# A change to a kernel

A Trainium2 kernel in Tile. Each change is traced through the code before it is run; then its result is given, and at the end why.

## The inputs

From the reference program:

~~~python
D_MODEL = 1024
BATCH = 1
SEQ = 512
DEPTH = 2
HEAD_DIM = 64
N_SLOTS = D_MODEL // HEAD_DIM
SB_HEADS = N_SLOTS // 2
SB_WIDTH = SB_HEADS * HEAD_DIM
DIFF_HEADS = N_SLOTS // 4
DIFF_VDIM = 2 * HEAD_DIM
DIFF_WIDTH = DIFF_HEADS * DIFF_VDIM
DIFF_QK_WIDTH = DIFF_HEADS * 2 * HEAD_DIM
EVEN_IN = 3 * SB_WIDTH + 2 * DIFF_QK_WIDTH + DIFF_WIDTH
DIL_HEADS = N_SLOTS
ODD_IN = 3 * DIL_HEADS * HEAD_DIM
DIL_BRANCHES = ((128, 1), (512, 4), (2048, 16))
W_MAX = 2048
Q_BLOCK = 128
NUM_BUCKETS = 32
MAX_DISTANCE = 128
D_FF = 4 * D_MODEL
PLE_DIM = 256
N_EVEN = (DEPTH + 1) // 2
N_ODD = DEPTH // 2
NORM_EPS = 1e-6
SUBLN_EPS = 1e-5
NEG = -1e30
kernel_name = "hybrid_stickbreak_diff_dilated_trunk"
_drawn_inputs = setup_inputs
def setup_inputs(seed: int = 0) -> dict:
    key = jax.random.key(seed)
    ks = jax.random.split(key, 24)
    nrm = jax.random.normal
    f32 = jnp.float32
    D = D_MODEL
    return {
        "x": nrm(ks[0], (BATCH, SEQ, D), f32),
        "p": nrm(ks[1], (DEPTH, BATCH, SEQ, PLE_DIM), f32),
        "t5_table": 0.5 * nrm(ks[2], (NUM_BUCKETS, N_SLOTS), f32),
        "w_in_even": nrm(ks[3], (N_EVEN, D, EVEN_IN), f32) * D ** -0.5,
        "w_out_even": nrm(ks[4], (N_EVEN, SB_WIDTH + DIFF_WIDTH, D), f32) * (SB_WIDTH + DIFF_WIDTH) ** -0.5,
        "lambda_q1": 0.1 * nrm(ks[5], (N_EVEN, HEAD_DIM), f32),
        "lambda_k1": 0.1 * nrm(ks[6], (N_EVEN, HEAD_DIM), f32),
        "lambda_q2": 0.1 * nrm(ks[7], (N_EVEN, HEAD_DIM), f32),
        "lambda_k2": 0.1 * nrm(ks[8], (N_EVEN, HEAD_DIM), f32),
        "subln_g": 1.0 + 0.02 * nrm(ks[9], (N_EVEN, DIFF_VDIM), f32),
        "w_in_odd": nrm(ks[10], (N_ODD, D, ODD_IN), f32) * D ** -0.5,
        "w_out_odd": nrm(ks[11], (N_ODD, DIL_HEADS * HEAD_DIM, D), f32) * (DIL_HEADS * HEAD_DIM) ** -0.5,
        "norm_mix_g": 1.0 + 0.02 * nrm(ks[12], (DEPTH, D), f32),
        "norm_mlp_g": 1.0 + 0.02 * nrm(ks[13], (DEPTH, D), f32),
        "w_mlp_up": nrm(ks[14], (DEPTH, D, D_FF), f32) * D ** -0.5,
        "w_mlp_down": nrm(ks[15], (DEPTH, D_FF, D), f32) * D_FF ** -0.5,
        "norm_ple_g": 1.0 + 0.02 * nrm(ks[16], (DEPTH, D), f32),
        "w_ple_gate": nrm(ks[17], (DEPTH, D, D), f32) * D ** -0.5,
        "w_ple_proj": nrm(ks[18], (DEPTH, PLE_DIM, D), f32) * PLE_DIM ** -0.5,
        "final_norm_g": 1.0 + 0.02 * nrm(ks[19], (D,), f32),
    }
def setup_inputs(seed=0):
    import zlib
    import numpy as np
    out = dict(_drawn_inputs(seed))
    spreads = {}
    factors = {'lambda_q1': 8.0,
     'lambda_k2': 2.956,
     'subln_g': 5.209,
     'norm_mix_g': 2.82,
     'norm_mlp_g': 2.744,
     'norm_ple_g': 8.0,
     'final_norm_g': 2.841}
    for name, (base, spread) in spreads.items():
        noise = np.random.default_rng([zlib.crc32(name.encode()), seed]).standard_normal(out[name].shape)
        drawn = base * np.exp(spread * noise) if base else spread * noise
        out[name] = __import__('jax').numpy.asarray(drawn.astype(out[name].dtype))
    for name, factor in factors.items():
        out[name] = (out[name] * factor).astype(out[name].dtype)
    return out
~~~

## The kernel

This version passes the check below.

~~~python
import math
from contextlib import ExitStack
import numpy as np
import concourse.bass as bass
import concourse.tile as tile
from concourse import mybir
from concourse.masks import make_identity
from concourse._compat import with_exitstack
F32 = mybir.dt.float32
F32R = mybir.dt.float32r
I32 = mybir.dt.int32
AF = mybir.ActivationFunctionType
ALU = mybir.AluOpType
AX = mybir.AxisListType
P = 128
D = 1024
S = 512
KT = D // P
QT = S // P
HD = 64
FF = 4 * D
PLE = 256
DEPTH = 2
NORM_EPS = 1e-6
SUBLN_EPS = 1e-5
LAMBDA_INIT = 0.8 - 0.6 * math.exp(-0.3 * 0)
BIG = 1e30
UL = 640
WARM = 16
PVLAG = 1
GROUPS = ((2, 3, 0, 1), (0, 1, 2, 3))
def _bucket(dist):
    n = np.maximum(dist, 0)
    nf = np.maximum(n, 1).astype(np.float32)
    large = 16 + (np.log(nf / np.float32(16)) / np.float32(math.log(8.0)) * np.float32(16)).astype(np.int32)
    return np.where(n < 16, n, np.minimum(large, 31))
def _consts():
    d = np.arange(UL) - P
    onehot = np.zeros((32, UL), np.float32)
    b = _bucket(d)
    onehot[b, np.arange(UL)] = 1.0
    offs = np.zeros((2, UL), np.float32)
    cnt = (
        ((d >= 0) & (d <= 128)).astype(np.int64)
        + ((d >= 0) & (d <= 512) & (d % 4 == 0))
        + ((d >= 0) & (d <= 2048) & (d % 16 == 0))
    )
    offs[0] = np.where(d >= 0, 0.0, BIG)
    offs[1] = np.where(cnt > 0, -np.log(np.maximum(cnt, 1)), BIG)
    return onehot, offs
@with_exitstack
def trunk(
    ctx: ExitStack,
    tc: tile.TileContext,
    xT, pT, gvec, t5_table, lambdas, w_in, w_outa, w_outb, w_up, w_down, w_gate, w_proj,
    final_norm_g, onehot, offs, out,
):
    nc = tc.nc
    uid = [0]
    def nm(s):
        uid[0] += 1
        return f"{s}_{uid[0]}"
    cpool = ctx.enter_context(tc.tile_pool(name="cpool", bufs=1))
    dpool = ctx.enter_context(tc.tile_pool(name="dpool", bufs=1, space=bass.MemoryType.DRAM))
    wpool = ctx.enter_context(tc.tile_pool(name="wpool", bufs=2))
    apool = ctx.enter_context(tc.tile_pool(name="apool", bufs=8))
    spool = ctx.enter_context(tc.tile_pool(name="spool", bufs=8))
    psum = ctx.enter_context(tc.tile_pool(name="psum", bufs=2, space=bass.MemoryType.PSUM))
    def const(shape, name, dtype=F32):
        return cpool.tile(shape, dtype, tag=name, name=name)
    T_BUFS = {"e": 4, "tmp": 1}
    def t2k(tag, pool=None):
        return (pool or spool).tile([P, S], F32, tag=tag, name=nm(tag), bufs=T_BUFS.get(tag, 2))
    def col(name="c"):
        return spool.tile([P, 1], F32, tag="col", name=nm(name), bufs=24)
    PS_BUFS = {"mm": 4, "sc": 2, "tp": 1, "pv": 1}
    def ps(tag):
        return psum.tile([P, S], F32, tag=tag, name=nm(tag), bufs=PS_BUFS[tag])
    wide = ["mm", "mm", "mm", "mm", "sc", "sc", "tp", "pv"]
    wide_i = [0]
    def ps_wide():
        t = ps(wide[wide_i[0] % 8])
        wide_i[0] += 1
        return t
    lo_eng = [nc.gpsimd]
    def wload(src):
        raw = wpool.tile([P, src.shape[-1]], F32, tag="raw", name=nm("raw"), bufs=2)
        nc.sync.dma_start(raw, src)
        return raw
    def wsplit(raw, i, nk, n, pool=None):
        bufs = 3 if pool is None else 4
        hi = (pool or wpool).tile([P, nk, n], F32R, tag="wh", name=nm("wh"), bufs=bufs)
        lo = (pool or wpool).tile([P, nk, n], F32R, tag="wl", name=nm("wl"), bufs=bufs)
        src = raw[:, i * nk * n:(i + 1) * nk * n].rearrange("p (k c) -> p k c", k=nk)
        nc.scalar.activation(hi, src, AF.Copy)
        lo_eng[0].tensor_tensor(lo, src, hi.bitcast(F32), op=ALU.subtract)
        return hi, lo
    def block(src, nk, n):
        raw = wload(src)
        return [wsplit(raw, i, nk, n) for i in range(src.shape[-1] // (nk * n))]
    def mm3(acc, lh, ll, rh, rl, start, stop):
        nc.tensor.matmul(acc, lh, rh, start=start, stop=False)
        nc.tensor.matmul(acc, lh, rl, start=False, stop=False)
        nc.tensor.matmul(acc, ll, rh, start=False, stop=stop)
    def lin(acc, wh, wl, ahl, k0, nk, start=True, stop=True):
        for k in range(nk):
            ah, al = ahl[k0 + k]
            mm3(acc, wh[:, k], wl[:, k], ah, al, start and k == 0, stop and k == nk - 1)
    def lin_units(accs, ws, ahl, k0, nk, outer):
        pairs = [(i, k) for k in range(nk) for i in range(len(accs))] if outer else \
            [(i, k) for i in range(len(accs)) for k in range(nk)]
        for i, k in pairs:
            ah, al = ahl[k0 + k]
            mm3(accs[i], ws[i][0][:, k], ws[i][1][:, k], ah, al, k == 0, k == nk - 1)
            yield 2.0
    def run(units):
        for _ in units:
            pass
    def interleave(units, total, steps):
        spent, at = 0.0, 0
        for cost in units:
            spent += cost
            while at < len(steps) and at * total < spent * len(steps):
                steps[at]()
                at += 1
        for step in steps[at:]:
            step()
    def split_tile(src, scale=None, bufs=8):
        hi = apool.tile([P, S], F32R, tag="hi", name=nm("hi"), bufs=bufs)
        lo = apool.tile([P, S], F32R, tag="lo", name=nm("lo"), bufs=bufs)
        if scale is None:
            nc.scalar.activation(hi, src, AF.Copy)
            nc.vector.tensor_tensor(lo, src, hi.bitcast(F32), op=ALU.subtract)
        else:
            nc.scalar.activation(hi, src, AF.Copy, scale=scale)
            nc.vector.scalar_tensor_tensor(lo, src, scale, hi.bitcast(F32), op0=ALU.mult, op1=ALU.subtract)
        return hi, lo
    ident = const([P, P], "ident")
    make_identity(nc, ident)
    ones_d = const([P, P], "ones_d")
    nc.vector.memset(ones_d, 1.0 / D)
    eps_n = const([P, 1], "eps_n")
    nc.vector.memset(eps_n, NORM_EPS)
    eps_s = const([P, 1], "eps_s")
    nc.vector.memset(eps_s, SUBLN_EPS)
    sbmask = const([P, P], "sbmask")
    nc.gpsimd.memset(sbmask, 0.0)
    nc.gpsimd.affine_select(
        out=sbmask, in_=sbmask, compare_op=ALU.is_gt, fill=-BIG, base=0,
        pattern=[[-1, P]], channel_multiplier=1,
    )
    def rsqrt(y, t, mean, eps, eps_t, scale=1.0, tables=None):
        ln = nc.scalar.activation(y, mean, AF.Ln, bias=eps_t, scale=scale)
        if tables is not None:
            order(ln.ins, tables)
        nc.scalar.activation(y, y, AF.Exp, scale=-0.5)
        nc.vector.tensor_tensor(t, y, y, op=ALU.mult)
        nc.vector.scalar_tensor_tensor(t, mean, eps / scale, t, op0=ALU.add, op1=ALU.mult)
        nc.vector.scalar_tensor_tensor(y, t, 3.0 / scale, y, op0=ALU.subtract, op1=ALU.mult)
    def use_tables(after):
        ins = nc.scalar.preload_act_table_set("natural_log_exp_and_others").ins
        for a in after:
            order(ins, a)
        return ins
    def order(later, earlier):
        tc.add_manual_dep(
            later, earlier.name,
            mybir.DependencyInfo(mybir.DependencyClass.NoSync, mybir.DependencyReason.DATA),
            reason="activation tables")
    class Norm:
        def __init__(self, kind, layer):
            self.kind, self.layer, self.hl, self.acc = kind, layer, {}, None
        def done(self, k, stats=True):
            self.hl[k] = split_tile(h[k], gcol(self.kind, self.layer, k))
            if stats:
                self.stats(k)
        def stats(self, k):
            if self.acc is None:
                self.acc = t2k("rstd")
                nc.scalar.activation(self.acc, h[k], AF.Square)
            else:
                sq = t2k("e")
                nc.scalar.activation(sq, h[k], AF.Square)
                nc.vector.tensor_tensor(self.acc, self.acc, sq, op=ALU.add)
        def finish(self, tables=None):
            mp = ps("tp")
            nc.tensor.matmul(mp, ones_d, self.acc, start=True, stop=True)
            rsqrt(self.acc, t2k("e"), mp, NORM_EPS, eps_n, tables=tables)
            return self.acc
        def parts(self):
            return [self.hl[k] for k in range(KT)]
    def newton(y, x, t):
        nc.vector.tensor_tensor(t, y, y, op=ALU.mult)
        nc.vector.scalar_tensor_tensor(t, t, -0.5, x, op0=ALU.mult, op1=ALU.mult)
        nc.vector.scalar_tensor_tensor(y, t, 1.5, y, op0=ALU.add, op1=ALU.mult)
    def rsqrt_cols(dst, x, t):
        nc.vector.tensor_scalar(dst.bitcast(I32), x.bitcast(I32), 1, None, op0=ALU.arith_shift_right)
        nc.vector.tensor_scalar(
            dst.bitcast(I32), dst.bitcast(I32), -1, 0x5F3759DF, op0=ALU.mult, op1=ALU.add)
        for _ in range(3):
            newton(dst, x, t)
    def tok_cols(rstd):
        rp = ps("tp")
        for t in range(QT):
            nc.tensor.transpose(rp[:, t * P:(t + 1) * P], rstd[:, t * P:(t + 1) * P], ident)
        rc = spool.tile([P, QT], F32, tag="rcol", name=nm("rcol"), bufs=2)
        nc.vector.tensor_scalar(rc, rp.rearrange("p (t c) -> p t c", c=P)[:, :, 0], -0.5, None, op0=ALU.mult)
        return rc
    h = [const([P, S], f"h{k}") for k in range(KT)]
    gcols = const([P, 49], "gcols")
    gsub = const([P, 1], "gsub")
    neglam = const([P, 1], "neglam")
    def gcol(kind, layer, k):
        j = 16 * kind + 8 * layer + k
        return gcols[:, j:j + 1]
    nc.scalar.preload_act_table_set("natural_log_exp_and_others")
    warm = ps("mm")
    for _ in range(WARM):
        nc.tensor.matmul(warm[:, 0:P], ident, ident, start=True, stop=True)
    norm = Norm(0, 0)
    raw0 = wpool.tile([P, 2 * KT * P], F32, tag="raw", name=nm("raw"), bufs=2)
    nc.sync.dma_start(gcols, gvec)
    for k in range(KT):
        nc.sync.dma_start(h[k], xT[k])
        if k in (0, 3):
            half = slice(0, KT * P) if k == 0 else slice(KT * P, 2 * KT * P)
            nc.sync.dma_start(raw0[:, half], w_in[0, 0, :, half])
    blk0 = []
    for k in range(KT):
        norm.done(k, stats=False)
        if k in (0, 3):
            lo_eng[0] = nc.vector
            blk0.append(wsplit(raw0, len(blk0), KT, P))
            lo_eng[0] = nc.gpsimd
    for k in range(KT):
        norm.stats(k)
    urow = dpool.tile([2, 16, UL], F32, tag="urow", name="urow")
    def prepare():
        a, b, c, d = (t2k("e") for _ in range(4))
        lamt = t2k("tmp")[:, 0:4 * HD].rearrange("p (j c) -> p j c", j=4)
        nc.sync.dma_start(d[0:32, 384:400], t5_table)
        nc.sync.dma_start(a[0:32], onehot[:, 0:512])
        nc.sync.dma_start(d[0:32, 0:128], onehot[:, 512:640])
        for l, m in enumerate((b, c)):
            nc.sync.dma_start(m[0:16], bass.AP(tensor=offs.tensor, offset=offs.offset + l * UL, ap=[[0, 16], [1, 512]]))
        nc.sync.dma_start(
            d[0:16, 128:384].rearrange("p (l c) -> p l c", l=2),
            bass.AP(tensor=offs.tensor, offset=offs.offset + 512, ap=[[0, 16], [UL, 2], [1, 128]]))
        nc.sync.dma_start(lamt, bass.AP(tensor=lambdas.tensor, offset=lambdas.offset, ap=[[0, P], [HD, 4], [1, HD]]))
        for c0, src, offm in ((0, a[0:32], (b[0:16], c[0:16])),
                              (512, d[0:32, 0:128], (d[0:16, 128:256], d[0:16, 256:384]))):
            up = ps("sc")[0:16, 0:src.shape[-1]]
            nc.tensor.matmul(up, d[0:32, 384:400], src, start=True, stop=True)
            for l in range(2):
                nc.vector.scalar_tensor_tensor(offm[l], up, -1.0, offm[l], op0=ALU.mult, op1=ALU.add)
                nc.sync.dma_start(urow[l, :, c0:c0 + src.shape[-1]], offm[l])
        nc.vector.tensor_tensor(lamt[:, 0:2, :], lamt[:, 0:2, :], lamt[:, 2:4, :], op=ALU.mult)
        lsum = const([P, 2], "lsum")
        nc.vector.reduce_sum(lsum, lamt[:, 0:2, :], axis=AX.X)
        nc.scalar.activation(lsum, lsum, AF.Exp)
        nc.vector.tensor_tensor(neglam, lsum[:, 1:2], lsum[:, 0:1], op=ALU.subtract)
        nc.vector.tensor_scalar(neglam, neglam, -LAMBDA_INIT, None, op0=ALU.add)
        nc.vector.tensor_scalar(gsub, gcols[:, 48:49], -0.5 * (D // P) * (1.0 - LAMBDA_INIT), None, op0=ALU.mult)
    def mixer(layer, norm, nxt):
        st = ExitStack()
        mpool = st.enter_context(tc.tile_pool(name=f"mpool{layer}", bufs=2))
        NSLOT = 13
        pth = [mpool.tile([P, NSLOT, P], F32R, tag=f"pth{i}", name=nm("pth"), bufs=1) for i in range(2)]
        ptl = [mpool.tile([P, NSLOT, P], F32R, tag=f"ptl{i}", name=nm("ptl"), bufs=1) for i in range(2)]
        for t in pth + ptl:
            nc.gpsimd.memset(t[:, 11, :].bitcast(F32), 0.0)
        pt_i = [0]
        ahl = norm.parts()
        stat = {}
        def statistics():
            stat["rstd"] = norm.finish(use_tables(sig_tail) if layer else None)
            stat["rcol"] = tok_cols(stat["rstd"])
        nblk = [0]
        def next_block():
            nblk[0] += 1
            return w_in[layer, nblk[0] - 1]
        first = []
        oT = [mpool.tile([P, S], F32, tag=f"o{k}", name=nm("o"), bufs=1) for k in range(KT)]
        def project(g, cur):
            kind = "dil" if layer else ("sb" if g < 2 else "diff")
            start = not first
            first.append(g)
            v = mpool.tile([P, QT, 512], F32R, tag="v", name=nm("v"), bufs=2)
            def values():
                raw = wload(next_block())
                accs = [ps_wide() if start else ps("mm") for _ in range(QT)]
                for half in range(2):
                    wh, wl = wsplit(raw, half, 4, 256)
                    for t in range(QT):
                        for k in range(4):
                            ah, al = ahl[4 * half + k]
                            tk = slice(t * P, (t + 1) * P)
                            mm3(accs[t][:, 0:256], ah[:, tk], al[:, tk], wh[:, k], wl[:, k],
                                half == 0 and k == 0, half == 1 and k == 3)
                            yield 1.0
                        if half == 1:
                            evacuate_values(t, accs[t])
            def evacuate_values(t, acc):
                sc = stat["rcol"][:, t:t + 1]
                if kind == "diff":
                    src = acc[:, 0:256]
                    vh, vl = v[:, t, 0:256], v[:, t, 256:512]
                else:
                    src = acc[:, 0:256].rearrange("p (a c) -> p a c", a=4)
                    vv = v[:, t, :].rearrange("p (a b c) -> p a b c", a=4, b=2)
                    vh, vl = vv[:, :, 0, :], vv[:, :, 1, :]
                nc.scalar.activation(vh, src, AF.Copy, scale=sc)
                nc.vector.scalar_tensor_tensor(vl, src, sc, vh.bitcast(F32), op0=ALU.mult, op1=ALU.subtract)
            heads = []
            def queries_keys():
                qscale = -0.5 * HD ** -0.5 if kind == "sb" else 0.5 * HD ** -0.5
                qk = []
                for isq in (True, False):
                    src = next_block()
                    blk = blk0 if isq and start and not layer else block(src, KT, P)
                    accs = [ps_wide() if start else ps("mm") for _ in range(2)]
                    if start:
                        yield from lin_units(accs, blk, ahl, 0, KT, True)
                        if isq:
                            statistics()
                        for i, acc in enumerate(accs):
                            evacuate(isq, i, acc, qk, qscale)
                    else:
                        for i, acc in enumerate(accs):
                            yield from lin_units([acc], [blk[i]], ahl, 0, KT, False)
                            evacuate(isq, i, acc, qk, qscale)
            def evacuate(isq, i, acc, qk, qscale):
                rstd = stat["rstd"]
                f = t2k("tmp")
                if isq:
                    nc.vector.scalar_tensor_tensor(f, acc, qscale, rstd, op0=ALU.mult, op1=ALU.mult)
                    q1 = [mpool.tile([P, S], F32R, tag="q1", name=nm("q1"), bufs=6) for _ in range(2)]
                    q2 = [mpool.tile([P, S], F32R, tag="q2", name=nm("q2"), bufs=6) for _ in range(2)]
                    for s in range(2):
                        a = slice(64 * s, 64 * s + 64)
                        b = slice(64 - 64 * s, 128 - 64 * s)
                        nc.scalar.activation(q1[s][a], f[a], AF.Copy)
                        nc.scalar.activation(q1[s][b], f[a], AF.Copy)
                        nc.vector.tensor_tensor(q2[s][a], f[a], q1[s][a].bitcast(F32), op=ALU.subtract)
                        nc.vector.tensor_tensor(q2[s][b], f[a], q1[s][a].bitcast(F32), op=ALU.subtract)
                    qk.append((q1, q2))
                else:
                    nc.vector.scalar_tensor_tensor(f, acc, -0.5, rstd, op0=ALU.mult, op1=ALU.mult)
                    kk = [mpool.tile([P, S], F32R, tag="kk", name=nm("kk"), bufs=6) for _ in range(2)]
                    for s in range(2):
                        a = slice(64 * s, 64 * s + 64)
                        b = slice(64 - 64 * s, 128 - 64 * s)
                        nc.scalar.activation(kk[s][a], f[a], AF.Copy)
                        nc.vector.tensor_tensor(kk[s][b], f[a], kk[s][a].bitcast(F32), op=ALU.subtract)
                    for s in range(2):
                        heads.append((qk[i][0][s], qk[i][1][s], kk[s]))
            cur.extend((g, kind, v, heads))
            if start:
                wide_i[0] = 0
                yield from queries_keys()
                yield from values()
            else:
                yield from values()
                yield from queries_keys()
        def scores(hd, i):
            q1, q2, kk = hd
            n = max(256, P * (i + 1))
            sp = ps("sc")
            qs = slice(i * P, (i + 1) * P)
            nc.tensor.matmul(sp[:, 0:n], q1[:, qs], kk[:, 0:n], start=True, stop=False)
            nc.tensor.matmul(sp[:, 0:n], q2[:, qs], kk[:, 0:n], start=False, stop=True)
            return sp
        def load_bias(slot):
            bt = mpool.tile([P, S], F32, tag="bias", name=nm("bias"), bufs=2)
            src = bass.AP(tensor=urow.tensor, offset=urow.offset + (layer * 16 + slot) * UL + 1, ap=[[1, P], [1, S]])
            nc.sync.dma_start(bt, src)
            return bt
        def soft(hd, bt, i):
            n = P * (i + 1)
            sp = scores(hd, i)
            e = t2k("e")
            mn, s, r = col("mn"), col("s"), col("r")
            nc.vector.tensor_tensor_reduce(
                e[:, 0:n], sp[:, 0:n], bt[:, 0:n][:, ::-1], op0=ALU.add, op1=ALU.min,
                scale=1.0, scalar=3e38, accum_out=mn)
            nc.scalar.activation(e[:, 0:n], e[:, 0:n], AF.Exp, scale=-1.0, bias=mn, accum_out=s)
            nc.vector.reciprocal(r, s)
            return e, r
        def transpose_in(e, i, pt):
            n = P * (i + 1)
            tp = ps("tp")
            for j in range(i + 1):
                nc.tensor.transpose(tp[:, j * P:(j + 1) * P], e[:, j * P:(j + 1) * P], ident)
            src = tp[:, 0:n].rearrange("p (j c) -> p j c", c=P)
            dh = pth[pt][:, i:i + 3 * i + 1:3, :]
            dl = ptl[pt][:, i:i + 3 * i + 1:3, :]
            nc.scalar.activation(dh, src, AF.Copy)
            nc.vector.tensor_tensor(dl, src, dh.bitcast(F32), op=ALU.subtract)
        def pv(parts):
            op = ps("pv")
            nmm = len(parts) * QT
            c = 0
            for j in range(QT):
                s0, q0 = (11, 256) if j == 3 else (4 * j, P * j)
                for stat, pt in parts:
                    mov = pt[:, s0:3 * j + 4, :].rearrange("p a b -> p (a b)")
                    nc.tensor.matmul(op[:, q0:S], stat(j), mov, start=c == 0, stop=c == nmm - 1)
                    c += 1
            return op
        def attend(g, kind, v, heads):
            LAG = 2
            nh = 2 if kind == "diff" else 4
            pts = [(pt_i[0] + x) % 2 for x in range(nh)]
            pt_i[0] += nh
            bias, ready = {}, {}
            def weights(x, i):
                n = P * (i + 1)
                if kind == "diff":
                    if i == 0:
                        slot = 8 + 2 * (2 * (g - 2) + x)
                        bias[x] = [load_bias(slot + m) for m in range(2)]
                    e0, r0 = soft(heads[2 * x], bias[x][0], i)
                    e1, r1 = soft(heads[2 * x + 1], bias[x][1], i)
                    nc.vector.tensor_scalar(e1[:, 0:n], e1[:, 0:n], r1, neglam, op0=ALU.mult, op1=ALU.mult)
                    nc.vector.scalar_tensor_tensor(
                        e0[:, 0:n], e0[:, 0:n], r0, e1[:, 0:n], op0=ALU.mult, op1=ALU.add)
                    return e0
                if kind == "dil":
                    if i == 0:
                        bias[x] = load_bias(4 * g + x)
                    e, r = soft(heads[x], bias[x], i)
                    nc.vector.tensor_scalar(e[:, 0:n], e[:, 0:n], r, None, op0=ALU.mult)
                    return e
                sp = scores(heads[x], i)
                dg = slice(i * P, (i + 1) * P)
                nc.vector.tensor_tensor(sp[:, dg], sp[:, dg], sbmask, op=ALU.add)
                e = t2k("e")
                kp = t2k("e")
                nc.scalar.activation(e[:, 0:n], sp[:, 0:n], AF.Sigmoid)
                sg = nc.scalar.activation(kp[:, 0:n], sp[:, 0:n], AF.Sigmoid, scale=-1.0)
                sig_tail[:] = [sg.ins]
                kr = kp[:, 0:n][:, ::-1]
                nc.vector.tensor_tensor_scan(kr, kr, kr, 1.0, op0=ALU.mult, op1=ALU.bypass)
                nc.vector.tensor_tensor(e[:, 0:n - 1], e[:, 0:n - 1], kp[:, 1:n], op=ALU.mult)
                return e
            def combine(x):
                hi, lo = pth[pts[x]], ptl[pts[x]]
                if kind == "diff":
                    vh = lambda j: v[:, j, P * x:P * x + P]
                    vl = lambda j: v[:, j, 256 + P * x:256 + P * x + P]
                    op = pv([(vh, hi), (vh, lo), (vl, hi)])
                    o = oT[2 * g + x]
                    nc.scalar.activation(o, op, AF.Copy)
                    return
                vs = lambda j: v[:, j, P * x:P * x + P]
                op = pv([(vs, hi), (vs, lo)])
                a = slice(64 * (x % 2), 64 * (x % 2) + 64)
                b = slice(64 - 64 * (x % 2), 128 - 64 * (x % 2))
                o = oT[2 * g + x // 2]
                nc.scalar.activation(o[a], op[b], AF.Copy)
                nc.vector.tensor_tensor(o[a], op[a], o[a], op=ALU.add)
            def subnorm(x):
                o = oT[2 * g + x]
                sq, rs = t2k("tmp2"), t2k("tmp2")
                nc.scalar.activation(sq, o, AF.Square)
                mp = ps("pv")
                nc.tensor.matmul(mp, ones_d, sq, start=True, stop=True)
                rsqrt(rs, sq, mp, SUBLN_EPS, eps_s, scale=float(D // P))
                nc.vector.scalar_tensor_tensor(o, o, gsub, rs, op0=ALU.mult, op1=ALU.mult)
            def step(n):
                if n < QT * nh:
                    ready[n] = weights(n // QT, n % QT)
                m = n - LAG
                if 0 <= m < QT * nh:
                    transpose_in(ready.pop(m), m % QT, pts[m // QT])
                m = n - LAG - PVLAG
                if m >= 0 and m % QT == QT - 1 and m // QT < nh:
                    combine(m // QT)
                    if kind == "diff":
                        subnorm(m // QT)
            return [(lambda n=n: step(n)) for n in range(QT * nh + LAG + PVLAG)]
        groups = GROUPS[layer]
        tiles = [2 * g + d for g in groups for d in range(2)]
        ohl = []
        def out_first():
            ohl.extend(split_tile(oT[k]) for k in tiles[0:6])
            for c in range(4):
                for i, ws in enumerate(block(w_outa[layer, c], 6, P)):
                    acc = ps("mm")
                    yield from lin_units([acc], [ws], ohl, 0, 6, False)
                    nc.vector.tensor_tensor(h[2 * c + i], h[2 * c + i], acc, op=ALU.add)
        cur = []
        run(project(groups[0], cur))
        if layer == 0:
            prepare()
        for g in groups[1:]:
            steps = attend(*cur)
            cur = []
            interleave(project(g, cur), 96.0, steps)
        interleave(out_first(), 96.0, attend(*cur))
        ohl += [split_tile(oT[k]) for k in tiles[6:8]]
        for c, (wh, wl) in enumerate(block(w_outb[layer], 2, 512)):
            for i in range(4):
                acc = ps_wide()
                cs = slice(i * P, (i + 1) * P)
                lin(acc, wh[:, :, cs], wl[:, :, cs], ohl, 6, 2)
                nc.vector.tensor_tensor(h[4 * c + i], h[4 * c + i], acc, op=ALU.add)
                nxt.done(4 * c + i)
        st.close()
    def mlp(layer, fpool, norm, nxt):
        ahl = norm.parts()
        rstd = None
        NCH = 4
        for ch in range(NCH):
            uhl = []
            for c in range(4):
                blk = block(w_up[layer, 4 * ch + c], KT, P)
                accs = [ps_wide() for _ in range(2)]
                run(lin_units(accs, blk, ahl, 0, KT, ch == 0 and c == 0))
                if rstd is None:
                    rstd = norm.finish(use_tables(sig_tail) if layer == 0 else None)
                for acc in accs:
                    u = t2k("u", fpool)
                    nc.vector.scalar_tensor_tensor(u, acc, 0.0, rstd, op0=ALU.max, op1=ALU.mult)
                    nc.scalar.activation(u, u, AF.Square, scale=0.5)
                    uh = fpool.tile([P, S], F32R, tag="uh", name=nm("uh"), bufs=12)
                    ul = fpool.tile([P, S], F32R, tag="ul", name=nm("ul"), bufs=12)
                    nc.scalar.activation(uh, u, AF.Copy)
                    nc.vector.tensor_tensor(ul, u, uh.bitcast(F32), op=ALU.subtract)
                    uhl.append((uh, ul))
            for c in range(4):
                blk = block(w_down[layer, 4 * ch + c], KT, P)
                for i in range(2):
                    acc = ps_wide()
                    lin(acc, blk[i][0], blk[i][1], uhl, 0, KT)
                    nc.vector.tensor_tensor(h[2 * c + i], h[2 * c + i], acc, op=ALU.add)
                    if ch == NCH - 1:
                        nxt.done(2 * c + i)
    def ple_input(layer, fpool):
        phl = []
        for k in range(2):
            pf = fpool.tile([P, S], F32, tag=f"pf{k}", name=nm("pf"), bufs=1)
            nc.sync.dma_start(pf, pT[layer, k])
            hi = fpool.tile([P, S], F32R, tag=f"ph{k}", name=nm("ph"), bufs=1)
            lo = fpool.tile([P, S], F32R, tag=f"pl{k}", name=nm("pl"), bufs=1)
            nc.scalar.activation(hi, pf, AF.Copy)
            nc.vector.tensor_tensor(lo, pf, hi.bitcast(F32), op=ALU.subtract)
            phl.append((hi, lo))
        return phl
    def ple_proj(layer, fpool):
        phl = ple_input(layer, fpool)
        pj = []
        for c, (wh, wl) in enumerate(block(w_proj[layer], 2, 512)):
            for i in range(4):
                acc = ps_wide()
                sl = slice(i * P, (i + 1) * P)
                for k in range(2):
                    if layer < DEPTH - 1:
                        mm3(acc, wh[:, k, sl], wl[:, k, sl], phl[k][0], phl[k][1], k == 0, k == 1)
                    else:
                        mm3(acc, phl[k][0][:, sl], phl[k][1][:, sl], wh[:, k], wl[:, k], k == 0, k == 1)
                t = fpool.tile([P, S], F32, tag=f"pj{4 * c + i}", name=nm("pj"), bufs=1)
                nc.scalar.activation(t, acc, AF.Copy)
                pj.append(t)
        return pj
    def ple_t(layer, fpool, pj, norm, nxt):
        ahl = norm.parts()
        for c in range(4):
            blk = block(w_gate[layer, c], KT, P)
            accs = [ps_wide() for _ in range(2)]
            run(lin_units(accs, blk, ahl, 0, KT, c == 0))
            if c == 0:
                rstd = norm.finish()
            for i, acc in enumerate(accs):
                k = 2 * c + i
                gt = t2k("gt", fpool)
                nc.vector.tensor_tensor(gt, acc, rstd, op=ALU.mult)
                sg = nc.scalar.activation(gt, gt, AF.Sigmoid, scale=-0.5)
                sig_tail[:] = [sg.ins]
                nc.vector.tensor_tensor(gt, gt, pj[k], op=ALU.mult)
                nc.vector.tensor_tensor(h[k], h[k], gt, op=ALU.add)
                nxt.done(k)
    def ple_final(layer, fpool, pj, norm):
        gb = fpool.tile([P, D], F32, tag="gb", name=nm("gb"), bufs=1)
        nc.sync.dma_start(gb, bass.AP(tensor=final_norm_g.tensor, offset=final_norm_g.offset, ap=[[0, P], [1, D]]))
        ahl = norm.parts()
        hk = []
        for t in range(QT):
            ht = fpool.tile([P, D], F32, tag=f"ht{t}", name=nm("ht"), bufs=1)
            for c in range(2):
                tp = ps("tp")
                for k in range(4):
                    nc.tensor.transpose(tp[:, k * P:(k + 1) * P], h[4 * c + k][:, t * P:(t + 1) * P], ident)
                nc.vector.tensor_copy(ht[:, 512 * c:512 * c + 512], tp)
            hk.append(ht)
        ssq = [fpool.tile([P, 3], F32, tag=f"ssq{t}", name=nm("ssq"), bufs=1) for t in range(QT)]
        done = []
        def finish(t, r, after=None):
            cp = nc.scalar.activation(hk[t][:, 0:512], hk[t][:, 0:512], AF.Copy, scale=r)
            nc.sync.dma_start(out[0, t * P:(t + 1) * P, 0:512], hk[t][:, 0:512])
            sc = nc.vector.scalar_tensor_tensor(
                hk[t][:, 512:1024], hk[t][:, 512:1024], r, gb[:, 512:1024], op0=ALU.mult, op1=ALU.mult)
            if after:
                order(cp.ins, after[0].ins)
                order(sc.ins, after[1].ins)
            nc.sync.dma_start(out[0, t * P:(t + 1) * P, 512:1024], hk[t][:, 512:1024])
        for c in range(2):
            gw = []
            for half in range(2):
                raw = wload(w_gate[layer, 2 * c + half])
                for b in range(2):
                    gw.append(wsplit(raw, b, 2, 512, pool=fpool))
            parts = [[(0, 512)]] * QT if c == 0 else [[(0, 512)]] * (QT - 1) + [[(0, 256), (256, 256)]]
            accs = [[ps_wide() for _ in pt] for pt in parts]
            def contract(t, b, i):
                tk = slice(t * P, (t + 1) * P)
                c0, n = parts[t][i]
                wh, wl = gw[b]
                for k in range(2):
                    ah, al = ahl[2 * b + k]
                    mm3(accs[t][i][:, 0:n], ah[:, tk], al[:, tk], wh[:, k, c0:c0 + n], wl[:, k, c0:c0 + n],
                        b == 0 and k == 0, b == 3 and k == 1)
            if c == 0:
                for b in range(4):
                    for t in range(QT):
                        contract(t, b, 0)
                    if b == 1:
                        rcol = tok_cols(norm.finish())
            for t in range(QT):
                last = c == 1 and t == QT - 1
                for i, (c0, n) in enumerate(parts[t]):
                    if c == 1:
                        for b in range(4):
                            contract(t, b, i)
                    gt = t2k("gt", fpool)[:, 0:n]
                    hs = hk[t][:, 512 * c + c0:512 * c + c0 + n]
                    sg = nc.scalar.activation(gt, accs[t][i][:, 0:n], AF.Sigmoid, scale=rcol[:, t:t + 1])
                    nc.vector.tensor_tensor(gt, gt, pj[4 * c + t][:, c0:c0 + n], op=ALU.mult)
                    ad = nc.vector.tensor_tensor(hs, hs, gt, op=ALU.add)
                    nc.scalar.activation(gt, hs, AF.Square, accum_out=ssq[t][:, c + i:c + i + 1])
                if c == 0:
                    nc.gpsimd.tensor_tensor(hk[t][:, 0:512], hk[t][:, 0:512], gb[:, 0:512], op=ALU.mult)
                    continue
                m, r, w = (spool.tile([P, 1], F32, tag="fin", name=nm("fin"), bufs=6) for _ in range(3))
                sq = ssq[t]
                nc.vector.tensor_tensor(m, sq[:, 0:1], sq[:, 1:2], op=ALU.add)
                nc.vector.tensor_scalar(m, m, 1.0 / D, NORM_EPS, op0=ALU.mult, op1=ALU.add)
                if last:
                    tables = use_tables([sg.ins])
                    ln = nc.scalar.activation(r, sq[:, 2:3], AF.Ln, scale=1.0 / D, bias=m)
                    order(ln.ins, tables)
                    nc.scalar.activation(r, r, AF.Exp, scale=-0.5)
                    nc.vector.scalar_tensor_tensor(m, sq[:, 2:3], 1.0 / D, m, op0=ALU.mult, op1=ALU.add)
                    newton(r, m, w)
                else:
                    rsqrt_cols(r, m, w)
                done.append((t, r))
                if t < QT - 2:
                    finish(*done.pop())
        for t, r in done[::-1]:
            finish(t, r, None if t == QT - 1 else (sg, ad))
    sig_tail = []
    for layer in range(DEPTH):
        n_mlp, n_ple, n_next = Norm(1, layer), Norm(2, layer), Norm(0, layer + 1)
        mixer(layer, norm, n_mlp)
        with tc.tile_pool(name=f"ppool{layer}", bufs=1) as ppool:
            lo_eng[0] = nc.vector
            pj = ple_proj(layer, ppool)
            with tc.tile_pool(name=f"fpool{layer}", bufs=1) as fpool:
                mlp(layer, fpool, n_mlp, n_ple)
            with tc.tile_pool(name=f"gpool{layer}", bufs=1) as gpool:
                if layer < DEPTH - 1:
                    ple_t(layer, gpool, pj, n_ple, n_next)
                else:
                    ple_final(layer, gpool, pj, n_ple)
        norm = n_next
        lo_eng[0] = nc.gpsimd
def _pack(w, rows, c0, n, subs, split_rows=False):
    t = np.stack([w[r * P:(r + 1) * P, c0:c0 + n] for r in rows], axis=1)
    if split_rows:
        t = t.reshape(P, subs, len(rows) // subs, n)
    else:
        t = t.reshape(P, len(rows), subs, n // subs).transpose(0, 2, 1, 3)
    return t.reshape(P, -1)
def _feeds(a):
    tiles = [[2 * g + d for g in gs for d in range(2)] for gs in GROUPS]
    all8 = range(KT)
    w_in = []
    for layer, w in enumerate((a["w_in_even"][0], a["w_in_odd"][0])):
        blocks = []
        for j, g in enumerate(GROUPS[layer]):
            if layer:
                q, k, v = 256 * g, D + 256 * g, 2 * D + 256 * g
            elif g < 2:
                q, k, v = 256 * g, 512 + 256 * g, 1024 + 256 * g
            else:
                q, k, v = 1536 + 256 * (g - 2), 2048 + 256 * (g - 2), 2560 + 256 * (g - 2)
            qk = [_pack(w, all8, c, 256, 2) for c in (q, k)]
            vv = [_pack(w, all8, v, 256, 2, True)]
            blocks += vv + qk if j else qk + vv
        w_in.append(blocks)
    w_out = (a["w_out_even"][0], a["w_out_odd"][0])
    up, down, gate, proj = (a[n] for n in ("w_mlp_up", "w_mlp_down", "w_ple_gate", "w_ple_proj"))
    layers = range(DEPTH)
    gs = [a[n].reshape(DEPTH * KT, P) for n in ("norm_mix_g", "norm_mlp_g", "norm_ple_g")] + [a["subln_g"]]
    onehot, offs = _consts()
    feeds = {
        "xT": a["x"][0].T.reshape(KT, P, S),
        "pT": a["p"][:, 0].transpose(0, 2, 1).reshape(DEPTH, 2, P, S),
        "gvec": np.concatenate(gs, axis=0).T,
        "t5_table": a["t5_table"],
        "lambdas": np.concatenate([a[n] for n in ("lambda_q1", "lambda_q2", "lambda_k1", "lambda_k2")], axis=0),
        "w_in": np.array(w_in),
        "w_outa": np.array([[_pack(w_out[l], tiles[l][:6], 256 * c, 256, 2) for c in range(4)] for l in layers]),
        "w_outb": np.array([_pack(w_out[l], tiles[l][6:], 0, D, 2) for l in layers]),
        "w_up": np.array([[_pack(up[l], all8, 256 * c, 256, 2) for c in range(16)] for l in layers]),
        "w_down": np.array([[_pack(down[l], range(8 * ch, 8 * ch + 8), 256 * c, 256, 2)
                             for ch in range(4) for c in range(4)] for l in layers]),
        "w_gate": np.array([[_pack(gate[0], all8, 256 * c, 256, 2) for c in range(4)],
                            [_pack(gate[1], range(4 * hf, 4 * hf + 4), 512 * c, 512, 2, True)
                             for c in range(2) for hf in range(2)]]),
        "w_proj": np.array([_pack(proj[l], range(2), 0, D, 2) for l in layers]),
        "final_norm_g": a["final_norm_g"],
        "onehot": onehot,
        "offs": offs,
    }
    return {n: np.ascontiguousarray(v) for n, v in feeds.items()}
_OUTS = [((1, S, D), "float32")]
def kernel(**inputs):
    import concourse.bacc as _bacc
    import concourse.tile as _tile
    from concourse.bass_utils import run_bass_kernel_spmd as _run
    nc = _bacc.Bacc("TRN2", target_bir_lowering=False, num_devices=1)
    arrays, args = {}, []
    for name, a in _feeds({n: np.asarray(v) for n, v in inputs.items()}).items():
        arrays[f"in_{name}_dram"] = a
        args.append(nc.dram_tensor(f"in_{name}_dram", a.shape, mybir.dt.from_np(a.dtype), kind="ExternalInput").ap())
    for i, (shape, dtype) in enumerate(_OUTS):
        dt = mybir.dt.from_np(np.dtype(dtype))
        args.append(nc.dram_tensor(f"out_{i}_dram", shape, dt, kind="ExternalOutput").ap())
    with _tile.TileContext(nc) as tc:
        trunk(tc, *args)
    r = _run(nc, [arrays], core_ids=[0])
    return r.results[0]["out_0_dram"]
~~~

## The check

Each version is built for the chip and then run in the instruction-level simulator with its race detector on. The run must end, and the outputs must be finite and agree with the reference within bounds. A version can fail by a data race, a semaphore race, a deadlock, NaN or inf, wrong values, a read of memory that it has not written, or a refusal by the build. The simulator fills memory that was never written with NaN and refuses most reads of bytes that still belong to an earlier tile. Tile gives a tile its slot at its first write; tiles of one tag take their slots in the order in which the code first writes them, while other ready work may be reordered; a deadlock over slots is found when the kernel is built.

## Change 1, to the kernel above

~~~diff
--- before.py
+++ after.py
@@ -69,8 +69,8 @@
     def const(shape, name, dtype=F32):
         return cpool.tile(shape, dtype, tag=name, name=name)
     T_BUFS = {"e": 4, "tmp": 1}
-    def t2k(tag, pool=None):
-        return (pool or spool).tile([P, S], F32, tag=tag, name=nm(tag), bufs=T_BUFS.get(tag, 2))
+    def t2k(tag, pool=None, dtype=F32):
+        return (pool or spool).tile([P, S], dtype, tag=tag, name=nm(tag), bufs=T_BUFS.get(tag, 2))
     def col(name="c"):
         return spool.tile([P, 1], F32, tag="col", name=nm(name), bufs=24)
     PS_BUFS = {"mm": 4, "sc": 2, "tp": 1, "pv": 1}
@@ -139,6 +139,8 @@
     make_identity(nc, ident)
     ones_d = const([P, P], "ones_d")
     nc.vector.memset(ones_d, 1.0 / D)
+    ones_r = const([P, P], "ones_r", F32R)
+    nc.vector.tensor_copy(ones_r, ones_d)
     eps_n = const([P, 1], "eps_n")
     nc.vector.memset(eps_n, NORM_EPS)
     eps_s = const([P, 1], "eps_s")
@@ -184,7 +186,11 @@
                 nc.vector.tensor_tensor(self.acc, self.acc, sq, op=ALU.add)
         def finish(self, tables=None):
             mp = ps("tp")
-            nc.tensor.matmul(mp, ones_d, self.acc, start=True, stop=True)
+            hi, lo = t2k("e", dtype=F32R), t2k("e", dtype=F32R)
+            nc.scalar.activation(hi, self.acc, AF.Copy)
+            nc.vector.tensor_tensor(lo, self.acc, hi.bitcast(F32), op=ALU.subtract)
+            nc.tensor.matmul(mp, ones_r, hi, start=True, stop=False)
+            nc.tensor.matmul(mp, ones_r, lo, start=False, stop=True)
             rsqrt(self.acc, t2k("e"), mp, NORM_EPS, eps_n, tables=tables)
             return self.acc
         def parts(self):
@@ -222,13 +228,13 @@
     nc.sync.dma_start(gcols, gvec)
     for k in range(KT):
         nc.sync.dma_start(h[k], xT[k])
-        if k in (0, 3):
+        if k in (0, 1):
             half = slice(0, KT * P) if k == 0 else slice(KT * P, 2 * KT * P)
             nc.sync.dma_start(raw0[:, half], w_in[0, 0, :, half])
     blk0 = []
     for k in range(KT):
         norm.done(k, stats=False)
-        if k in (0, 3):
+        if k in (0, 1):
             lo_eng[0] = nc.vector
             blk0.append(wsplit(raw0, len(blk0), KT, P))
             lo_eng[0] = nc.gpsimd
@@ -476,9 +482,10 @@
                 m = n - LAG - PVLAG
                 if m >= 0 and m % QT == QT - 1 and m // QT < nh:
                     combine(m // QT)
-                    if kind == "diff":
-                        subnorm(m // QT)
-            return [(lambda n=n: step(n)) for n in range(QT * nh + LAG + PVLAG)]
+                m -= 1
+                if kind == "diff" and m >= 0 and m % QT == QT - 1 and m // QT < nh:
+                    subnorm(m // QT)
+            return [(lambda n=n: step(n)) for n in range(QT * nh + LAG + PVLAG + (kind == "diff"))]
         groups = GROUPS[layer]
         tiles = [2 * g + d for g in groups for d in range(2)]
         ohl = []
@@ -497,7 +504,7 @@
             steps = attend(*cur)
             cur = []
             interleave(project(g, cur), 96.0, steps)
-        interleave(out_first(), 96.0, attend(*cur))
+        interleave(out_first(), 60.0, attend(*cur))
         ohl += [split_tile(oT[k]) for k in tiles[6:8]]
         for c, (wh, wl) in enumerate(block(w_outb[layer], 2, 512)):
             for i in range(4):
@@ -595,15 +602,15 @@
             hk.append(ht)
         ssq = [fpool.tile([P, 3], F32, tag=f"ssq{t}", name=nm("ssq"), bufs=1) for t in range(QT)]
         done = []
-        def finish(t, r, after=None):
+        def finish(t, r, after=()):
             cp = nc.scalar.activation(hk[t][:, 0:512], hk[t][:, 0:512], AF.Copy, scale=r)
             nc.sync.dma_start(out[0, t * P:(t + 1) * P, 0:512], hk[t][:, 0:512])
             sc = nc.vector.scalar_tensor_tensor(
                 hk[t][:, 512:1024], hk[t][:, 512:1024], r, gb[:, 512:1024], op0=ALU.mult, op1=ALU.mult)
-            if after:
-                order(cp.ins, after[0].ins)
-                order(sc.ins, after[1].ins)
+            for a in after:
+                order(cp.ins, a.ins)
             nc.sync.dma_start(out[0, t * P:(t + 1) * P, 512:1024], hk[t][:, 512:1024])
+            return sc
         for c in range(2):
             gw = []
             for half in range(2):
@@ -649,7 +656,7 @@
                     tables = use_tables([sg.ins])
                     ln = nc.scalar.activation(r, sq[:, 2:3], AF.Ln, scale=1.0 / D, bias=m)
                     order(ln.ins, tables)
-                    nc.scalar.activation(r, r, AF.Exp, scale=-0.5)
+                    ex = nc.scalar.activation(r, r, AF.Exp, scale=-0.5)
                     nc.vector.scalar_tensor_tensor(m, sq[:, 2:3], 1.0 / D, m, op0=ALU.mult, op1=ALU.add)
                     newton(r, m, w)
                 else:
@@ -658,7 +665,7 @@
                 if t < QT - 2:
                     finish(*done.pop())
         for t, r in done[::-1]:
-            finish(t, r, None if t == QT - 1 else (sg, ad))
+            finish(t, r, () if t == QT - 1 else (ex,))
     sig_tail = []
     for layer in range(DEPTH):
         n_mlp, n_ple, n_next = Norm(1, layer), Norm(2, layer), Norm(0, layer + 1)
~~~

### Trace

1. The hunks, in order:
   - `t2k` gains `dtype`; tags and the `[P, S]` shape stay.
   - `ones_r`, a `[P, P]` F32R constant in `cpool`, is written by `nc.vector.tensor_copy`.
   - `Norm.finish` takes two more `e` tiles (`hi`, `lo`) and replaces one fp32 matmul by two F32R matmuls into the `tp` bank.
   - The second half of `raw0` is loaded at k=1 instead of k=3, and split at k=1.
   - `subnorm` runs one step after `combine`, and the step list of a diff group grows by one.
   - The total for `out_first` becomes 60.0.
   - The final `finish` takes an `after` tuple and orders only `cp`; `ex` names the last Exp, and the order on `sc` goes.

2. SBUF space, since `ones_r` adds 512 bytes per partition. Padding is to 32 bytes.
   - `cpool`: four `[P,P]` tiles 2048, `h` 16384, `gcols` 224, `eps_n`, `eps_s`, `gsub`, `neglam`, `lsum` 160, giving 18816.
   - `wpool`: `raw` 2 x 8192, `wh` 3 x 4096, `wl` 3 x 4096, giving 40960.
   - `apool`: 16 x 2048 = 32768.
   - `spool`: `e` 8192, `tmp` 2048, `rstd` 4096, `tmp2` 4096, `col` 768, `rcol` 64, `fin` 192, giving 19456.
   - `mpool`: `pth` and `ptl` 4 x 6656 = 26624, `oT` 16384, `v` 16384, `q1`, `q2`, `kk` 36864, `bias` 4096, giving 100352.

   The sum is 212352. The Trainium skill's SBUF page gives 224 KiB less 16 KiB of descriptor scratch, which is 212992. That leaves 640 bytes. Small builder constants are not printed, so a narrow margin remains, but the printed total fits. The later phases are smaller: `ppool` 16384 plus the MLP pool 53248 is well under `mpool`.

3. Who writes `ones_r` before its first read? `nc.vector.tensor_copy(ones_r, ones_d)` follows the memset of `ones_d`, and Tile tracks both dependencies. The value 1/1024 is a power of two, so rounding to F32R keeps it exact. `ones_d` is still read by `subnorm` in fp32, paired with fp32 `sq`. Neither matmul mixes the two dtypes.

4. `finish` operands: `nc.scalar.activation(hi, self.acc, AF.Copy)` rounds to F32R, and `lo` is `self.acc - hi` through a bitcast. Both are written as F32R by their producers, as `split_tile` does with its operands. ACT and DVE write SBUF; TensorE reads SBUF and writes fp32 PSUM. Width is 512, one bank. The first matmul has `start=True` and covers the whole bank with M=128; the second has `start=False`, so it adds at every element. No other group shares that bank while it is live. Values: hi plus lo carries the sum of squares to well past single F32R precision, and `lo` loses only its own rounding. The mean stays close to the fp32 one.

5. Does `rsqrt` overwrite `self.acc` too early? Its Ln writes `y = self.acc` after reading `mp`, and `mp` needs both matmuls, which need `hi` and `lo`. The reads of `self.acc` by Copy and the subtraction therefore precede the Ln through data, besides the tracked write-after-read.

6. Can the `e` slots deadlock? There are four. `finish` first writes `hi`, then `lo`, then the temporary `t` in `rsqrt`: three tiles. Each `sq` from `stats` is released after its addition into `acc`, which `hi` itself waits for. In the mixer, `statistics()` runs inside `run(project(groups[0], cur))`, where no attend steps exist; `prepare()` takes its four tiles afterwards. The tiles of `finish` need only `acc` and the `tp` bank, neither held by something waiting on a later `e`. In `mlp`, `ple_t` and `ple_final` no other live `e` is held across the call. This closes.

7. Does the extra `Copy` disturb the table order? The Trainium skill's ScalarE page says copy is in every set. Ln keeps `order(ln.ins, tables)`, so the new instruction can sit either side of the preload.

8. `raw0`: at k=0 the slice is 0:1024, at k=1 it is 1024:2048. The test in the split loop also uses (0, 1), so `len(blk0)` is 0 and then 1, and `wsplit` reads those same slices. `blk0` still has two entries. `h[k]` is loaded for all k=0..7. Tile orders every read after its DMA, so only load timing changes.

9. The subnorm steps by hand, diff group, nh=2. The list has 8+2+1+1 = 12 entries, n=0..11.
   - n=0: m becomes -3, then -4; neither branch runs.
   - n=6: m=3, `combine(0)`; then m=2, nothing.
   - n=7: m=4, no combine; m=3, `subnorm(0)`.
   - n=10: m=7, `combine(1)`.
   - n=11: m=8 gives no combine; m=7, `subnorm(1)`.

   At n=11 the guards `n < 8` and `m < 8` (9) stop weights and transposes. Both calls happen exactly once. Other kinds keep their length because the boolean adds 0, with 4 heads giving n=0..18.

10. Bank `pv` has one slot. `combine(0)` writes `op` and its ACT Copy into `oT` releases it; `subnorm(0)` then takes it, released after `rsqrt`; `combine(1)` comes three steps later. Order of first write matches this. For `e` in a diff step, two ready tiles plus `e0`, `e1` are four, and `transpose_in` pops the oldest afterwards. `subnorm` uses `tmp2`, so the delay adds none.

11. Could `oT` be read before the later `subnorm(1)`? `interleave` flushes n=11 before it returns, so before the next group's `attend`. `out_first` splits `tiles[0:6]`, groups 2, 3 and 0 in layer 0, all flushed. Layer 0's last group is 1, an sb group without subnorm.

12. The 60.0 total: `out_first` yields 6 x 2.0 for each of 8 units, 96. With 19 steps, the test `at * 60 < spent * 19` lets at=18 run once spent passes 56.8, so all run within the generator. None is skipped or repeated. Steps write `oT` of `tiles[6:8]`, which are split only after `interleave` returns. `out_first` holds `mm`; steps hold `sc`, `tp`, `pv`, so they do not compete for banks.

13. Final `finish`: t=0 and t=1 finish at once; t=2 and t=3 remain in `done`. Reversed, t=3 runs with `()`, then t=2 with `(ex,)`. `ex` is assigned at `last`, before that loop. `order(cp.ins, ex.ins)` joins two ACT instructions, the later one traced after, so no cycle forms. Does `ex` wait on `cp` of t=2? `ex` needs `r` and `m` of t=3; `fin` has six slots, and of the earlier `fin` tiles only `r` of t=2 is held for a `finish` traced later, so t=3 gets its slots without it. No loop.

14. Dropping the order on `sc`: it reads `hk[2][:, 512:1024]`, `r` of t=2 and `gb`. The addition and the Square on that slice and the Newton writes of `r` are data dependencies that Tile tracks. `ad` belongs to t=3's tile, so nothing relied on it for values. `sc` is returned and unused.

15. Weighing: no certain fault was found. The tightest point is SBUF, 640 bytes inside the limit in step 2. The riskiest new access is `finish` overwriting `self.acc` after `hi` and `lo` read it, closed by `nc.tensor.matmul(mp, ones_r, lo, start=False, stop=True)`, which Ln depends on. The forecast is that the version passes, with a build refusal for space as the leading residual risk.

Verdict before the run: it passes the check (chance of passing: 88 in 100).

### Result

The version passed the check.

## Why change 1 passed

A near version produced NaN or inf:

~~~text
output 0 (1, 512, 1024): relative error nan (under 2e-2 is asked for); farthest at (0, 0, 512): nan for -1.2759382724761963; 262144 of 524288 elements are not finite
~~~

From that version to this one:

~~~diff
--- before.py
+++ after.py
@@ -610,6 +610,6 @@
             for a in after:
                 order(cp.ins, a.ins)
-            return cp, sc
             nc.sync.dma_start(out[0, t * P:(t + 1) * P, 512:1024], hk[t][:, 512:1024])
+            return sc
         for c in range(2):
             gw = []
~~~

The place easiest to break is the end of `ple_final`. The change gives the inner `finish` a return value, and everything below a `return` is never issued. Here `return sc` stands after `nc.sync.dma_start(out[0, t * P:(t + 1) * P, 512:1024], hk[t][:, 512:1024])`, so both column halves of every token tile are stored.

The near version had `return cp, sc` above that store. Its Python function ended before the DMA was traced, for all four calls. Each call then left 128 rows by 512 columns unwritten, and 4 x 128 x 512 = 262144, exactly the count of non-finite elements in the message. The farthest element, (0, 0, 512), is the first column of the missing half. The simulator fills unwritten memory with NaN, so the missing store shows as NaN and not as a wrong value.

The rule comes from the code's own control flow, and the message confirms it.

Elsewhere the version holds. `hi` and `lo` are both consumed by the two matmuls before Ln overwrites `self.acc`. Every `subnorm` runs once, at n=7 and n=11.

On a chip. No chip run of this version is shown, and a pass in the simulator leaves that open.

The trace in hindsight. The forecast was right. Steps 4, 5, 9 and 13 carry most of it. Step 14 says `sc` "is returned and unused" but never checks that the second store precedes the `return`, the point on which the near version failed.

Step 2 is false in "`ppool` 16384": `ple_input` also takes `pf`, `ph` and `pl` for two k from that pool, 6 x 2048 = 12288, so it is 28672. With 53248 that makes 81920, still under the 100352 of `mpool`. The 212352 total and 640-byte margin recount correctly.

The pass settles the doubt over the unprinted builder constants in step 2, and that the F32R split of step 4, whose precision no line states, stays within the bound.

To carry over. When a change adds a `return` to a helper that issues instructions, check that every store it must trace stands above that `return`, and that the stores together cover the whole output.
